# A change to a kernel

A Trainium2 kernel in Tile. Each change is traced through the code before it is run; then its result is given, and at the end why.

## The inputs

From the reference program:

~~~python
D_MODEL = 1024
BATCH = 1
SEQ = 1024
DEPTH = 2
N_MEM = 256
X_HEADS = 4
X_HEAD_DIM = 128
X_WIDTH = X_HEADS * X_HEAD_DIM
MLA_HEADS = 12
QK_NOPE = 128
QK_ROPE = 64
V_HEAD = 128
Q_LORA = 384
KV_LORA = 256
ROPE_THETA = 10000.0
MIX_WIDTH = MLA_HEADS * V_HEAD
INNER = MIX_WIDTH + X_WIDTH
RWKV_HEAD = 64
RWKV_HEADS = MIX_WIDTH // RWKV_HEAD
DECAY_LORA = 64
ICLR_LORA = 64
GN_EPS = 64e-5
NORM_EPS = 1e-6
Q_BLOCK = 128
N_MIXERS = 2
N_MLA = (DEPTH + 1) // 2
N_RWKV = DEPTH // 2
MLA_IN = Q_LORA + KV_LORA + QK_ROPE + X_WIDTH + INNER
RWKV_SHIFT = 3 * MIX_WIDTH + DECAY_LORA + ICLR_LORA
RWKV_IN = RWKV_SHIFT + X_WIDTH + INNER
kernel_name = 'hybrid_mla_rwkv7_memxattn_gated'
_first_inputs = setup_inputs
_narrow_inputs = setup_inputs
~~~

The reference program's inputs, by name, type and shape:

~~~text
x: float32 [1, 1024, 1024]
mem: float32 [1, 256, 1024]
positions: int32 [1, 1024]
norm_g: float32 [2, 1024]
mem_norm_g: float32 [2, 1024]
w_mem_kv: float32 [2, 1024, 1024]
w_in_mla: float32 [1, 1024, 3264]
mla_q_norm_g: float32 [1, 384]
mla_kv_norm_g: float32 [1, 256]
mla_w_uq: float32 [1, 384, 2304]
mla_w_ukv: float32 [1, 256, 3072]
w_in_rwkv: float32 [1, 1024, 7296]
rwkv_mu: float32 [1, 4736]
rwkv_w0: float32 [1, 1536]
rwkv_w2: float32 [1, 64, 1536]
rwkv_a0: float32 [1, 1536]
rwkv_a2: float32 [1, 64, 1536]
rwkv_k_k: float32 [1, 1536]
rwkv_k_a: float32 [1, 1536]
rwkv_r_k: float32 [1, 1536]
rwkv_gn_w: float32 [1, 1536]
rwkv_gn_b: float32 [1, 1536]
w_out: float32 [2, 2048, 1024]
final_g: float32 [1024]
~~~

## The kernel

This version passes the check below. Parts that the changes do not touch are left out, as marked.

~~~python
from contextlib import ExitStack
import numpy as np
import concourse.bass as bass
from concourse import mybir
F32 = mybir.dt.float32
F32R = mybir.dt.float32r
BF16 = mybir.dt.bfloat16
I32 = mybir.dt.int32
AF = mybir.ActivationFunctionType
ALU = mybir.AluOpType
AX = mybir.AxisListType
PSUM = bass.MemoryType.PSUM
DRAM = bass.MemoryType.DRAM
P = 128
T = 512
S = 1024
D = 1024
NH = 12
C0 = float(np.exp(-0.5))
S0 = (10, 10, 0)
B0 = 12
MH = (13, 14, 15, 16)
EG = 1
F0 = ((20, 4), (21, 4), (22, 4), (23, 8), (24, 13))
F1 = ((25, 12), (26, 16))
ATT_SCALE = float(192.0 ** -0.5)
MEM_SCALE = float(128.0 ** -0.5)
NEG = -1.0e30
TWO_PI = 6.283185307179586
HALF_PI = 1.5707963267948966
RC1 = 6.28125
RC2 = float(np.float32(round((TWO_PI - RC1) * 2.0**21) / 2.0**21))
RC3 = float(np.float32(TWO_PI - RC1 - RC2))
CCOL, CONES, CI, CB, CAM, CU = 0, 8, 136, 264, 392, 648
NCST = CU + 256
PNG, PMG, PFG, PQG, PKVG, PMU, PW0 = 0, 16, 32, 40, 43, 45, 82
PA0, PKK, PKA, PRK, PGW, PGB = PW0 + 12, PW0 + 24, PW0 + 36, PW0 + 48, PW0 + 60, PW0 + 72
NPRM = PW0 + 84
def interleave(*gens):
    live = [[0, n, g] for g, n in gens]
    while live:
        it = min(live, key=lambda x: (x[0] + 1) / x[1])
        it[0] += 1
        if next(it[2], "end") == "end":
            live.remove(it)
class Build:
    def __init__(self, tc, A, st):
        self.tc, self.nc, self.A = tc, tc.nc, A
        self.n = 0
        pool = lambda name, bufs, **kw: st.enter_context(tc.tile_pool(name=name, bufs=bufs, **kw))
        self.const = pool("const", 1)
        self.wp = pool("w", 4)
        self.w2p = pool("w2", 1)
        self.ws = pool("ws", 4)
        self.smp = pool("sm", 4)
        self.heap = pool("heap", 54)
        self.heap2 = pool("heap2", 12)
        self.mmp = pool("mmp", 2, space=PSUM)
        self.dram = pool("dram", 1, space=DRAM)
        self.ysp = [None, None]
        dt = lambda s: self.dram.tile([P, T], F32, tag=s, name=s)
        self.mkd = [[dt(f"mk{l}{i}") for i in range(2)] for l in range(2)]
        self.mvd = [[dt(f"mv{l}{i}") for i in range(2)] for l in range(2)]
        self.carry = [self.dram.tile([P, P], F32, tag=f"cr{p}", name=f"cr{p}") for p in range(NH)]
        self.setup()
    def name(self, s):
        self.n += 1
        return f"{s}_{self.n}"
    def g(self, shape=(P, T), dt=F32, s="g"):
        return self.heap.tile(list(shape), dt, tag="g", name=self.name(s))
    def e(self, s, dt=F32):
        return self.heap2.tile([P, T], dt, tag="e", name=self.name(s))
    def c(self, shape, dt, s):
        return self.const.tile(list(shape), dt, tag=s, name=s)
# ... lines 75 to 90 left out
    def pc(self, i):
        return self.prm[:, i : i + 1]
    def split(self, hi, lo, src):
        self.nc.scalar.copy(hi, src)
        self.nc.vector.tensor_sub(lo, src, hi.bitcast(F32))
    def split_scaled(self, src, scale, s):
        hi, lo = self.g(dt=F32R, s=s + "h"), self.g(dt=F32R, s=s + "l")
        self.nc.scalar.activation(hi[:], src, AF.Copy, scale=scale)
        self.nc.vector.scalar_tensor_tensor(lo[:], src, scale, hi[:].bitcast(F32), ALU.mult, ALU.subtract)
        return hi, lo
    def split_g(self, src, s):
        hi, lo = self.g(dt=F32R, s=s + "h"), self.g(dt=F32R, s=s + "l")
        self.split(hi[:], lo[:], src)
        return hi, lo
    def weights(self, src, cols=1024):
        nc = self.nc
        res = []
        for c in range(0, cols, T):
            n = min(T, cols - c)
            raw = self.wp.tile([P, T], F32, tag="wr", name=self.name("wr"))
            hi = self.ws.tile([P, T], F32R, tag="wh", name=self.name("wh"))
            lo = self.ws.tile([P, T], F32R, tag="wl", name=self.name("wl"))
            nc.sync.dma_start(raw[:, :n], src[:, c : c + n])
            nc.scalar.copy(hi[:, :n], raw[:, :n])
            nc.gpsimd.tensor_sub(lo[:, :n], raw[:, :n], hi[:, :n].bitcast(F32))
            res.append((hi, lo))
        return res
    def mm3(self, ps, a, b, start, stop):
        mm = self.nc.tensor.matmul
        mm(ps, a[0], b[0], start=start, stop=False)
        mm(ps, a[0], b[1], start=False, stop=False)
        mm(ps, a[1], b[0], start=False, stop=stop)
    def mmt(self):
        return self.mmp.tile([P, T], F32, tag="mm", name=self.name("mm"))
    def gemm(self, ps, w, x, K, cw=128):
        per = T // cw
        for k in range(K):
            hi, lo = w[k // per]
            o = (k % per) * cw
            self.mm3(ps, (hi[:, o : o + cw], lo[:, o : o + cw]), x[k], k == 0, k == K - 1)
    def squares(self, acc, x, N=T):
        nc = self.nc
        if acc is None:
            acc = self.g(s="sqa")
            nc.scalar.activation(acc[:, :N], x, AF.Square)
        else:
            sq = self.g(s="sqb")
            nc.scalar.activation(sq[:, :N], x, AF.Square)
            nc.vector.tensor_add(acc[:, :N], acc[:, :N], sq[:, :N])
        return acc
    def rstd(self, acc, width, aux, N=T):
        nc = self.nc
        ps = aux()
        nc.tensor.matmul(ps[:, :N], self.ones, acc[:, :N], start=True, stop=True)
        std = self.g(s="std")
        nc.scalar.activation(std[:, :N], ps[:, :N], AF.Sqrt, bias=self.eps_n, scale=1.0 / width)
        r = self.g(s="rstd")
        nc.vector.reciprocal(r[:, :N], std[:, :N])
        return r
    def normed(self, x, gcol, r, N=T):
        t = self.g(s="nrm")
        self.nc.vector.scalar_tensor_tensor(t[:, :N], x, self.pc(gcol), r[:, :N], ALU.mult, ALU.mult)
        return t
    def mem_norm(self, l, aux):
        nc, A = self.nc, self.A
        raw = []
        for i in range(4):
            t = self.g(s="memr")
            nc.sync.dma_start(t[:], A["memT"][:, i * T : (i + 1) * T])
            raw.append(t)
        half = lambda k: raw[k // 2][:, (k % 2) * 256 : (k % 2) * 256 + 256]
        acc = None
        for k in range(8):
            acc = self.squares(acc, half(k), 256)
        r = self.rstd(acc, D, aux, 256)
        ms = []
        for i in range(4):
            t = self.g(s="mn")
            for j in range(2):
                k = 2 * i + j
                nc.vector.scalar_tensor_tensor(
                    t[:, j * 256 : j * 256 + 256], half(k), self.pc(PMG + l * 8 + k), r[:, :256], ALU.mult, ALU.mult
                )
            hi, lo = self.split_g(t[:], "m")
            for j in range(2):
                ms.append((hi[:, j * 256 : j * 256 + 256], lo[:, j * 256 : j * 256 + 256]))
        return ms
    def mem_kv(self, l, ms):
        nc, A = self.nc, self.A
        mk, mv = [], []
        for h in range(4):
            if h % 2 == 0:
                mk.append(self.g([P, 2, 256], s="mk"))
            w = self.weights(A["wmk"][l, h])
            ps = self.mmt()
            self.gemm(ps[:, :256], w, ms, 8)
            nc.scalar.copy(mk[-1][:, h % 2, :], ps[:, :256])
        for cb in range(2):
            ws = self.weights(A["wmv"][l, cb, 0]) + self.weights(A["wmv"][l, cb, 1])
            ps = self.mmt()
            for mb in range(2):
                for k in range(8):
                    hi, lo = ws[k // 2]
                    o = (k % 2) * 256
                    m = tuple(x[:, mb * P : mb * P + P] for x in ms[k])
                    self.mm3(
                        ps[:, mb * 256 : mb * 256 + 256], m, (hi[:, o : o + 256], lo[:, o : o + 256]), k == 0, k == 7
                    )
            t = self.g(s="mv")
            nc.scalar.copy(t[:], ps[:])
            mv.append(t)
        for i, t in enumerate(mk):
            nc.sync.dma_start(self.mkd[l][i][:].rearrange("p (h m) -> p h m", h=2), t[:])
        for i, t in enumerate(mv):
            nc.sync.dma_start(self.mvd[l][i][:], t[:])
    def softmax(self, segs, out=None):
        nc = self.nc
        sm = self.smp.tile([P, 8], F32, tag="sm", name=self.name("sm"))
        n = len(segs)
        for i, (ps, own, _) in enumerate(segs):
            nc.vector.tensor_reduce(sm[:, i : i + 1], ps[:, :own], AX.X, ALU.max, negate=True)
# ... lines 212 to 221 left out
        for p, (ps, own, _) in zip(out, segs):
            nc.vector.tensor_scalar_mul(p[:, :own], p[:, :own], sm[:, 4:5])
        return out
    def mem_attn(self, l, h, q, s_tile, pt_tile, o_tile):
        nc = self.nc
        raw = self.g(s="mkr")
        nc.sync.dma_start(raw[:, :256], self.mkd[l][h // 2][:, h % 2 * 256 : h % 2 * 256 + 256])
        src = self.mvd[l][h // 2][:].rearrange("p (b c) -> p b c", b=2)[:, :, h % 2 * P : h % 2 * P + P]
        nc.sync.dma_start(raw[:, 256:].rearrange("p (b c) -> p b c", b=2), src)
        k = self.g(dt=F32R, s="mks")
        self.split(k[:, :256], k[:, 256:], raw[:, :256])
        k = (k[:, :256], k[:, 256:])
        v = self.g([P, 2, 2, P], F32R, s="mvs")
        self.split(v[:, 0], v[:, 1], raw[:, 256:].rearrange("p (b c) -> p b c", b=2))
        pr = []
        for j in range(4):
# ... lines 238 to 244 left out
        for mb in range(2):
            pt = pt_tile()
            for j in range(4):
                nc.tensor.transpose(pt[:, j * P : j * P + P], pr[j][:, mb * P : mb * P + P], self.ident)
            hl = self.split_g(pt[:], "mpt")
            self.mm3(ps_o[:], (v[:, 0, mb, :], v[:, 1, mb, :]), (hl[0][:], hl[1][:]), mb == 0, mb == 1)
        return ps_o
    def out_proj(self, l, hf, xin, fin, ring, tile, groups=((12, 16), (0, 4), (4, 8), (8, 12)), direct=None):
        nc, A = self.nc, self.A
        xs, acc = [], None
        for k0, k1 in groups:
            raw, ys = [], []
            for k in range(k0, k1):
                t = direct(k) if direct else None
                if t is None:
                    t = self.g(s="yr")
                    nc.sync.dma_start(t[:], self.ysp[l][k][hf][:])
                raw.append(t)
            for t in raw:
                hi, lo = ring(s="yh", dt=F32R), ring(s="yl", dt=F32R)
                self.split(hi[:], lo[:], t[:])
                ys.append((hi[:], lo[:]))
            n = (k1 - k0) * P
            for m in range(8):
                if k0 == groups[0][0]:
                    xs.append(self.g(s="xr"))
                    nc.sync.dma_start(xs[m][:], xin(m, hf))
                o = m % 2 * T + k0 % 4 * P
                ws = self.weights(A["wo"][l, k0 // 4, m // 2][:, o : o + n], n)
                ps = tile()
                self.gemm(ps[:], ws, ys, k1 - k0)
                nc.vector.tensor_add(xs[m][:], ps[:], xs[m][:])
                if k0 == groups[-1][0]:
                    acc = self.squares(acc, xs[m][:])
                    fin(m, xs[m], acc)
                yield
    def norm_split(self, xs, acc, gcol, aux, second=0):
        nc = self.nc
        r = self.rstd(acc, D, aux)
        for k, x in enumerate(xs):
            nc.vector.scalar_tensor_tensor(x[:], x[:], self.pc(gcol + k), r[:], ALU.mult, ALU.mult)
            hi, lo = ((self.e if k < second else self.g)(s=s, dt=F32R) for s in ("xnh", "xnl"))
            self.split(hi[:], lo[:], x[:])
            yield hi[:], lo[:]
    def layer0(self):
        nc, A, tc = self.nc, self.A, self.tc
        with ExitStack() as st:
            pool = lambda name, bufs, **kw: st.enter_context(tc.tile_pool(name=name, bufs=bufs, **kw))
            lp = pool("l0", 1)
            psb = pool("l0b", 3, space=PSUM)
            pst = pool("l0t", 2, space=PSUM)
            pso = pool("l0o", 1, space=PSUM)
            b_tile = lambda: psb.tile([P, T], F32, tag="b", name=self.name("b"))
            t_tile = lambda: pst.tile([P, T], F32, tag="pt", name=self.name("pt"))
            o_tile = lambda: pso.tile([P, T], F32, tag="po", name=self.name("po"))
            tl = lambda shape, dt, s: lp.tile(list(shape), dt, tag=s, name=s)
            xn, rx = [], []
            def load_x(hf):
                raws = [self.g(s="x") for _ in range(8)]
                for k, t in enumerate(raws):
                    nc.sync.dma_start(t[:], A["xT"][k * P : k * P + P, hf * T : hf * T + T])
                yield
                acc, xs = None, []
                xn.append(xs)
                for k, t in enumerate(raws):
                    hi, lo, g = self.g(dt=F32R, s="xh"), self.g(dt=F32R, s="xl"), self.pc(PNG + k)
                    nc.scalar.activation(hi[:], t[:], AF.Copy, scale=g)
                    nc.vector.scalar_tensor_tensor(lo[:], t[:], g, hi[:].bitcast(F32), ALU.mult, ALU.subtract)
                    acc = self.squares(acc, t[:])
                    xs.append((hi[:], lo[:]))
                    if k == 7:
                        rx.append(self.rstd(acc, D, b_tile))
                    yield
            def proj(i, hfs=(0, 1)):
                w = self.weights(A["wu0"][i])
                res = []
                for hf in hfs:
                    ps = self.mmt()
                    self.gemm(ps[:], w, xn[hf], 8)
                    t = self.e("u")
                    nc.vector.tensor_mul(t[:], ps[:], rx[hf][:])
                    res.append(t)
                return res
            raw = [[None] * 6 for _ in range(2)]
            def low(hf):
                for i in range(6):
                    w = self.weights(A["wu0"][i])
                    ps = self.mmt()
                    self.gemm(ps[:], w, xn[hf], 8)
                    t = raw[hf][i] = self.e("c")
                    nc.scalar.copy(t[:], ps[:])
                    nc.vector.tensor_mul(t[:], t[:], rx[hf][:])
                    yield
            def lora(i0, n, gcol, hf, alloc):
                acc = None
                for t in raw[hf][i0 : i0 + n]:
                    acc = self.squares(acc, t[:])
                r = self.rstd(acc, n * P, b_tile)
                res = []
                for i, t in enumerate(raw[hf][i0 : i0 + n]):
                    nc.vector.scalar_tensor_tensor(t[:], t[:], self.pc(gcol + i), r[:], ALU.mult, ALU.mult)
                    hi, lo = (alloc(f"c{x}{i0 + i}{hf}") for x in "hl")
                    self.split(hi[:], lo[:], t[:])
                    res.append((hi[:], lo[:]))
                return res
            cos, sin = tl([P, S], F32, "cos"), tl([P, S], F32, "sin")
            def tables(hf):
                pi = self.heap.tile([P, T], I32, tag="g", name=self.name("pos"))
                nc.sync.dma_start(pi[:], A["pos"][:, hf * T : hf * T + T].broadcast_to([P, T]))
                ang, n = self.g(s="ang"), self.g(s="rn")
                nc.vector.tensor_copy(ang[:], pi[:])
                nc.vector.tensor_scalar_mul(ang[:], ang[:], self.col(0))
                nc.vector.tensor_scalar_mul(n[:], ang[:], 1.0 / TWO_PI)
                ni = self.heap.tile([P, T], I32, tag="g", name=self.name("ni"))
                nc.vector.tensor_copy(ni[:], n[:])
                nc.vector.tensor_copy(n[:], ni[:])
                for rc in (RC1, RC2, RC3):
                    nc.vector.scalar_tensor_tensor(ang[:], n[:], -rc, ang[:], ALU.mult, ALU.add)
                for sg in (1.0, -1.0):
                    nc.vector.tensor_scalar(n[:], ang[:], sg, TWO_PI / 2, ALU.mult, ALU.is_gt)
                    nc.vector.scalar_tensor_tensor(ang[:], n[:], -sg * TWO_PI, ang[:], ALU.mult, ALU.add)
                nc.vector.tensor_scalar(ang[:], ang[:], 3.1415925, -3.1415925, ALU.min, ALU.max)
                sl = slice(hf * T, hf * T + T)
                nc.scalar.activation(sin[:, sl], ang[:], AF.Sin)
                nc.vector.tensor_scalar_mul(sin[:, sl], sin[:, sl], self.col(4))
                nc.vector.scalar_tensor_tensor(n[:], ang[:], -1.0, ang[:], ALU.mult, ALU.max)
                nc.scalar.activation(cos[:, sl], n[:], AF.Sin, bias=self.col(3), scale=-1.0)
            def rope(q, hf):
                sl = slice(hf * T, hf * T + T)
                sw, t = self.g(s="rs"), self.g(s="rt")
                for b in range(4):
                    nc.sync.dma_start(sw[32 * b : 32 * b + 32, :], q[32 * (b ^ 1) : 32 * (b ^ 1) + 32, :])
                nc.vector.tensor_mul(t[:], q[:], cos[:, sl])
                nc.gpsimd.tensor_mul(sw[:], sw[:], sin[:, sl])
                nc.vector.tensor_add(t[:], t[:], sw[:])
                return t
            idb, msk = tl([P, P], BF16, "idb"), tl([P, P], BF16, "msk")
            self.ysp[0] = [[self.dram.tile([P, T], F32, tag=f"y0_{k}_{hf}", name=f"y0_{k}_{hf}") for hf in range(2)] for k in range(16)]
            gsp = [[self.dram.tile([P, T], F32, tag=f"g0_{k}_{hf}", name=f"g0_{k}_{hf}") for hf in range(2)] for k in range(16)]
            cq, ckv, kr = [], [], []
            def lows(hf):
                cq.append(lora(0, 3, PQG, hf, lambda s: tl([P, T], F32R, s)))
                yield
                ckv.append(lora(3, 2, PKVG, hf, lambda s: self.g(dt=F32R, s=s)))
                yield
                kr.append(self.split_g(rope(raw[hf][5], hf)[:], "kr"))
                yield
            for _ in load_x(0):
                pass
            later = load_x(1)
            next(later)
            steps = low(0)
            next(steps)
            next(steps)
            nc.sync.dma_start(self.cst[:, CI:], A["cst"][:, CI:])
            nc.vector.tensor_copy(idb[:], self.ident)
            nc.gpsimd.memset(msk[:], 0.0)
            nc.gpsimd.affine_select(
                out=msk[:], in_=msk[:], pattern=[[-1, P]], compare_op=ALU.is_ge, fill=NEG, base=0, channel_multiplier=1
            )
            interleave((later, 8), (steps, 4))
            def gate(m):
                res = proj(10 + m)
                for t in res:
                    nc.scalar.activation(t[:], t[:], AF.Silu)
                return res
            def mem_heads():
                for h in range(4):
                    qs = [self.split_scaled(t[:], MEM_SCALE, "qm") for t in proj(6 + h)]
                    yield
                    gates = gate(12 + h)
                    yield
                    for hf in range(2):
                        q = (qs[hf][0][:], qs[hf][1][:])
                        po = self.mem_attn(0, h, q, b_tile, t_tile, o_tile)
                        y = self.g(s="y")
                        nc.vector.tensor_mul(y[:], po[:], gates[hf][:])
                        nc.sync.dma_start(self.ysp[0][12 + h][hf][:], y[:])
                        yield
            def gates():
                for m in range(12):
                    for hf, t in enumerate(gate(m)):
                        nc.sync.dma_start(gsp[m][hf][:], t[:])
                    yield
            tables(0)
            steps = low(1)
            interleave((steps, 3), (lows(0), 3))
            ms, early = [], gates()
            def memory():
                ms.extend(self.mem_norm(0, b_tile))
                yield
                tables(1)
                yield
            interleave((steps, 3), (memory(), 2))
            for _ in range(2):
                next(early)
            self.mem_kv(0, ms)
            interleave((mem_heads(), 16), (early, 10), (lows(1), 9))
            heads = [dict() for _ in range(NH)]
            def project(h):
                hp, hd = h // 2, heads[h]
                rot = []
                if h % 2 == 0:
                    w = self.weights(A["wuq"][12 + hp], 384)
                    hd["qr"], heads[h + 1]["qr"] = [], []
                    for hf in range(2):
                        ps = self.mmt()
                        self.gemm(ps[:], w, cq[hf], 3)
                        q = self.g(s="rq")
                        nc.scalar.activation(q[:], ps[:], AF.Copy, scale=ATT_SCALE)
                        rot.append(rope(q, hf))
                        yield
                hd["qn"], hd["kn"] = [], []
                w = self.weights(A["wuq"][h], 384)
                for hf in range(2):
                    ps = self.mmt()
                    self.gemm(ps[:], w, cq[hf], 3)
                    hd["qn"].append(self.split_scaled(ps[:], ATT_SCALE, "qn"))
                    yield
                w = self.weights(A["wkn"][h], 256)
                for hf in range(2):
                    ps = self.mmt()
                    self.gemm(ps[:], w, ckv[hf], 2)
                    hd["kn"].append(self.split_g(ps[:], "kn"))
                    yield
                for t in rot:
                    a, b = self.g(dt=F32R, s="qsa"), self.g(dt=F32R, s="qsb")
                    nc.scalar.copy(a[0:64, :], t[0:64, :])
                    nc.scalar.copy(b[64:128, :], t[64:128, :])
                    nc.vector.tensor_sub(a[64:128, :], t[0:64, :], a[0:64, :].bitcast(F32))
                    nc.vector.tensor_sub(b[0:64, :], t[64:128, :], b[64:128, :].bitcast(F32))
                    hd["qr"].append(a)
                    heads[h + 1]["qr"].append(b)
                if h % 2 == 0:
                    w = self.weights(A["wv"][hp], 512)[0]
                    hd["v"] = heads[h + 1]["v"] = []
                    for tb in range(4):
                        ps = self.mmt()
                        for j in range(2):
                            t0 = (tb % 2 * 2 + j) * P
                            for k in range(2):
                                c = ckv[tb // 2][k]
                                self.mm3(
                                    ps[:, j * 256 : j * 256 + 256],
                                    (c[0][:, t0 : t0 + P], c[1][:, t0 : t0 + P]),
                                    (w[0][:, k * 256 : k * 256 + 256], w[1][:, k * 256 : k * 256 + 256]),
                                    k == 0,
                                    k == 1,
                                )
                        hd["v"].append(self.split_g(ps[:], "v"))
                        yield
            def scores(h, gq):
# ... lines 497 to 500 left out
                for j in range(2):
# ... lines 502 to 506 left out
                    for kh in range((nk + T - 1) // T):
# ... lines 508 to 510 left out
                        kn = hd["kn"][kh]
                        ps = b_tile()
                        o = ps[:, :n]
                        mm(o, qh, kn[0][:, :n], start=True, stop=False)
                        mm(o, qh, kn[1][:, :n], start=False, stop=False)
                        mm(o, ql, kn[0][:, :n], start=False, stop=False)
                        mm(o, qs, kr[kh][0][:, :n], start=False, stop=False)
                        last = k0 + full == nk
                        mm(o, qs, kr[kh][1][:, :n], start=False, stop=not last)
                        if last:
                            mm(ps[:, own - k0 - P : own - k0], idb[:], msk[:], start=False, stop=True)
                        segs.append((ps, min(T, own - k0), full))
                    res.append(self.softmax(segs, [self.e("p") for _ in segs]))
                return res
            def values(h, gq, pr):
                hd = heads[h]
# ... lines 527 to 531 left out
                for kb2 in range(nk // 256):
                    pt = t_tile()
                    for i in range(2):
                        for j in range(2):
                            o, kb = i * 256 + j * P, kb2 * 2 + i
                            src = pr[j][kb // 4][:, kb % 4 * P : kb % 4 * P + P]
                            nc.tensor.transpose(pt[:, o : o + P], src, self.ident)
                    hl = self.split_g(pt[:], "pt")
                    for i in range(2):
                        kb = kb2 * 2 + i
# ... lines 542 to 554 left out
            def attend():
                tasks = [(h, gq) for h in range(NH) for gq in range(4)]
                ahead = 2
                prs = [scores(*t) for t in tasks[:ahead]]
                for i, t in enumerate(tasks):
                    if i + ahead < len(tasks):
                        prs.append(scores(*tasks[i + ahead]))
                    yield
                    values(*t, prs[i])
                    yield
            for _ in project(0):
                pass
            for _ in project(1):
                pass
            att = attend()
            for h in range(NH):
                nxt = project(h + 2) if h + 2 < NH else iter(())
                for i in range(8):
                    next(att)
                    next(nxt, None)
                for _ in nxt:
                    pass
    def layer1(self, x1, first, second):
        nc, A, tc = self.nc, self.A, self.tc
        with ExitStack() as st:
            pool = lambda name, bufs, **kw: st.enter_context(tc.tile_pool(name=name, bufs=bufs, **kw))
# ... lines 581 to 587 left out
            a_tile = lambda: psa.tile([P, T], F32, tag="a", name=self.name("a"))
            b_tile = lambda: psb.tile([P, T], F32, tag="b", name=self.name("b"))
            c_tile = lambda: psc.tile([P, T], F32, tag="c", name=self.name("c"))
            y_tile = lambda: psy.tile([P, T], F32, tag="y", name=self.name("y"))
            x_tile = lambda: psx.tile([P, T], F32, tag="x", name=self.name("mm"))
            tl = lambda shape, dt, s: lp.tile(list(shape), dt, tag=s, name=s)
            rmask = tl([P, T], BF16, "rmask")
            nc.gpsimd.memset(rmask[:], 1.0)
            nc.gpsimd.memset(rmask[:].rearrange("p (c t) -> p c t", t=64)[:, :, 0:1], 0.0)
            prev = tl([P, 37], F32, "prev")
            nc.vector.memset(prev[:], 0.0)
            ARs = [tl([P, 8, 256], F32, f"AR{i}") for i in range(3)]
            XTs = [tl([P, 8, 64], F32, f"XT{i}") for i in range(2)]
            U2 = tl([P, 4, P], F32, "U2")
            for t in ARs + XTs + [U2]:
                nc.gpsimd.memset(t[:], 0.0)
            self.ysp[1] = [[self.dram.tile([P, T], F32, tag=f"y1_{k}_{hf}", name=f"y1_{k}_{hf}") for hf in range(2)] for k in range(16)]
            am = self.cst[:, CAM : CAM + 256]
            env = dict(rmask=rmask, am=am, ip=ip, a_tile=a_tile, b_tile=b_tile, c_tile=c_tile, y_tile=y_tile)
            xns, twa = [None, None], [tl([P, T], F32R, f"twa{i}") for i in range(2)]
            items = [dict(AR=ARs[i % 3], XT=XTs[i % 2], U2=U2, p=i % NH, hf=i // NH, twa=twa) for i in range(2 * NH)]
            def proj(i, hf, tile=self.mmt):
                w = self.weights(A["wu1"][i])
                ps = tile()
                self.gemm(ps[:], w, xns[hf], 8)
                return ps
            def shifted(i, hf):
                ps = proj(i, hf)
                t = self.g(s="u")
                nc.scalar.activation(t[:], ps[:], AF.Copy, scale=self.omu[:, i : i + 1])
                mu = self.pc(PMU + i)
                nc.vector.scalar_tensor_tensor(t[:, 1:], ps[:, : T - 1], mu, t[:, 1:], ALU.mult, ALU.add)
                pv = prev[:, i : i + 1]
                nc.vector.scalar_tensor_tensor(t[:, 0:1], pv, mu, t[:, 0:1], ALU.mult, ALU.add)
                if hf == 0:
                    nc.vector.tensor_copy(pv, ps[:, T - 1 :])
                return t
            def begin(hf):
                def load(k):
                    t = self.g(s="x1")
                    nc.sync.dma_start(t[:], x1(k, 1))
                    return t
                xs = first[0][0] if hf == 0 else map(load, range(8))
                xns[hf] = []
                for x in self.norm_split(xs, first[hf][1], PNG + 8, a_tile, 6 * hf):
                    xns[hf].append(x)
                    yield
            def low_rank(hf):
                wa, (tw, ta) = shifted(36, hf), twa
                nc.scalar.activation(wa[0:64, :], wa[0:64, :], AF.Tanh)
                nc.scalar.copy(tw[0:64, :], wa[0:64, :])
                nc.scalar.copy(ta[64:128, :], wa[64:128, :])
                nc.vector.tensor_sub(tw[64:128, :], wa[0:64, :], tw[0:64, :].bitcast(F32))
                nc.vector.tensor_sub(ta[0:64, :], wa[64:128, :], ta[64:128, :].bitcast(F32))
            def gate(m, hf, tile=self.mmt):
                ps = proj(41 + m, hf, tile)
                sg = self.g(s="sg")
                nc.scalar.activation(sg[:], ps[:], AF.Silu)
                return sg
            def gated(m, hf, mix, sg):
                nc.vector.tensor_mul(sg[:], mix, sg[:])
                nc.sync.dma_start(self.ysp[1][m][hf][:], sg[:])
            def project(i):
                d = items[i]
                for j, n in enumerate("rkv"):
                    d[n] = shifted(12 * j + d["p"], d["hf"])
                    yield
            def early_gates(*its):
                for i in its:
                    items[i]["sg"] = gate(items[i]["p"], items[i]["hf"])
                    yield
            def scan(i):
                d = items[i]
                if "sg" not in d:
                    d["sg"] = gate(d["p"], d["hf"])
                    yield
                yield from self.scan(d, env)
                nc.sync.dma_start(self.ysp[1][d["p"]][d["hf"]][:], d["sg"][:])
                yield
            def mem_head(h, hf):
                ps = proj(37 + h, hf, x_tile)
                q = self.split_scaled(ps[:], MEM_SCALE, "qm")
                yield
                sg = gate(12 + h, hf, x_tile)
                yield
                po = self.mem_attn(1, h, (q[0][:], q[1][:]), a_tile, a_tile, x_tile)
                gated(12 + h, hf, po[:], sg)
            def finish(hf):
                res = [[], None]
                def fin(m, t, acc):
                    res[0].append(t)
                    res[1] = acc
                groups = ((12, 16), (0, 4), (4, 8)) + (((8, 12),) if hf == 0 else ((8, 10), (10, 11), (11, 12)))
                direct = lambda k: items[NH + k]["sg"] if hf == 1 and 8 <= k < 12 else None
                yield from self.out_proj(1, hf, x1, fin, self.g, lambda: (self.mmt if now[0] >= N else x_tile)(), groups, direct)
                r = self.rstd(res[1], D, self.mmt)
                for m, x in enumerate(res[0]):
                    nc.vector.scalar_tensor_tensor(x[:], x[:], self.pc(PFG + m), r[:], ALU.mult, ALU.mult)
                    nc.sync.dma_start(A["out"][m * P : m * P + P, hf * T : hf * T + T], x[:])
                yield
            def part(gen, n):
                for _ in range(n):
                    next(gen, None)
                    yield
            N, now = 2 * NH, [0]
            stages = [(project, 4), (lambda i: self.prep(items[i], env), 18), (lambda i: self.invert(items[i], env), 13), (scan, 13)]
            extra = {}
            add = lambda step, gen, n: extra.setdefault(step, []).append((gen, n + 1))
            for step, n in enumerate(S0):
                add(step, part(second, n), n)
            halves = [finish(0), finish(1)]
            for h in range(4):
                add(8 + h, mem_head(h, 0), 3)
# ... lines 701 to 704 left out
            for step, n in F0:
                add(step, part(halves[0], n), n)
            for step, n in F1:
                add(step, part(halves[1], n), n)
            interleave((part(second, B0), B0), (begin(0), 8))
            low_rank(0)
            other = begin(1)
            add(NH - 1, part(other, 6), 6)
            for step in range(N + 3):
                now[0] = step
                if step == NH:
                    for _ in other:
                        pass
                gens = []
                for i, (f, n) in reversed(list(enumerate(stages))):
                    if 0 <= step - i < N:
                        gens.append((f(step - i), n))
                interleave(*gens, *extra.get(step, []))
                if step == NH:
                    low_rank(1)
            for g in halves:
                for _ in g:
                    pass
    def prep(self, d, env):
        p, r, k, v, AR = (d[x] for x in ("p", "r", "k", "v", "AR"))
# ... lines 730 to 732 left out
        mm = nc.tensor.matmul
        V, G, ACT = nc.vector, nc.gpsimd, nc.scalar
        ck = lambda t: t[:].rearrange("p (c t) -> p c t", t=64)
        w2, wh, wl = (self.w2p.tile([P, 256], dt, tag=s, name=self.name(s)) for s, dt in (("w2", F32), ("w2h", F32R), ("w2l", F32R)))
# ... lines 737 to 751 left out
        n = self.smp.tile([P, 8], F32, tag="n", name=self.name("n"))
# ... lines 753 to 778 left out
        f = self.smp.tile([P, 16], F32, tag="f", name=self.name("f"))
# ... lines 780 to 789 left out
        BK = [self.g([P, 4, P], s="BK") for _ in range(2)]
        SAV, BKT, AM = [], [], []
# ... lines 792 to 829 left out
        sysd = self.dram.tile([2, 16, 32, 32], F32, tag=f"sys{p % 2}", name=self.name("sysd"))
# ... lines 831 to 842 left out
    def invert(self, d, env):
        XT, U2, inv, sysd = (d[x] for x in ("XT", "U2", "inv", "sysd"))
        A21 = inv[0:32]
        ip, b_tile = env["ip"], env["b_tile"]
        nc = self.nc
        mm = nc.tensor.matmul
        V, G, ACT = nc.vector, nc.gpsimd, nc.scalar
        As = ip.tile([P, 32, 32], F32, tag="As", name=self.name("As"))
# ... lines 851 to 854 left out
        U = ip.tile([P, 32, 8], F32, tag="U", name=self.name("U"))
        tmp = ip.tile([P, 32, 8], F32, tag="tmp", name=self.name("tmp"))
        E = V
# ... lines 858 to 870 left out
        for ih in range(2):
            yield
            ps = b_tile()
            for i in range(4):
                nc.tensor.transpose(ps[0:32, i * P : i * P + P], U[:, :, ih * 4 + i], self.ident)
# ... lines 876 to 887 left out
        for hd in range(2):
            r0 = hd * 64
            for b in range(2):
# ... lines 891 to 893 left out
                )
        ps = b_tile()
        for g4 in range(4):
            mm(
# ... lines 898 to 904 left out
        for q in range(4):
            ACT.copy(
                M1[32 * q : 32 * q + 32], ps[32 * q : 32 * q + 32, :].rearrange("p (g f) -> p g f", f=P)[:, :, 32 * q : 32 * q + 32]
            )
        ps = b_tile()
        for g4 in range(4):
            mm(ps[0:32, g4 * P : g4 * P + P], M1[:, g4, :], U2[:, g4, :], start=True, stop=True)
# ... lines 912 to 914 left out
    def scan(self, d, env):
        p, hf, AR, XT, f, SAV, BKT, AM, bonus = (d[x] for x in ("p", "hf", "AR", "XT", "f", "SAV", "BKT", "AM", "bonus"))
        c_tile, y_tile = env["c_tile"], env["y_tile"]
        nc = self.nc
        mm = nc.tensor.matmul
        V, G, ACT = nc.vector, nc.gpsimd, nc.scalar
        ck = lambda t: t[:].rearrange("p (c t) -> p c t", t=64)
        S0 = self.g([P, 4, P], s="S0")
        cur = S0[:, 0, :]
        if hf == 0:
            G.memset(cur, 0.0)
# ... lines 926 to 928 left out
        Y = self.g([P, 4, P], s="yT")
        for i in range(2):
            py = y_tile()
            for j in range(4):
# ... lines 933 to 937 left out
                gm = self.smp.tile([P, P], F32, tag="gm", bufs=2, name=self.name("gm"))
# ... lines 939 to 948 left out
                sc = self.smp.tile([P, P], F32, tag="sc", bufs=3, name=self.name("sc"))
                ACT.activation(sc[:], cur, AF.Copy, scale=fc)
                cur = S0[:, (c + 1) % 4, :]
                V.scalar_tensor_tensor(cur, pn[:, :P], fc, sc[:], ALU.mult, ALU.add)
                if c == 7 and hf == 0:
                    nc.sync.dma_start(self.carry[p][:], cur)
                yield
            src = py[:].rearrange("p (a c f) -> p a c f", a=2, c=2)
            for b in range(2):
                for hd in range(2):
                    ACT.copy(
                        Y[b * 64 : b * 64 + 64, 2 * i : 2 * i + 2, hd * 64 : hd * 64 + 64],
                        src[hd * 64 : hd * 64 + 64, :, b, hd * 64 : hd * 64 + 64],
                    )
        yg = Y[:].rearrange("p i (h v) -> p (i h) v", h=2)
        m = self.smp.tile([P, 16], F32, tag="m", name=self.name("m"))
        wide = lambda x: x.unsqueeze(2).broadcast_to([P, 8, 64])
        V.tensor_reduce(m[:, 0:8], yg, AX.X, ALU.add)
        V.scalar_tensor_tensor(yg, wide(m[:, 0:8]), -1.0 / 64, yg, ALU.mult, ALU.add)
        ys = self.g([P, 8, 64], s="ys")
        ACT.activation(ys[:], yg, AF.Square)
        V.tensor_reduce(m[:, 8:16], ys[:], AX.X, ALU.add)
        ACT.activation(m[:, 8:16], m[:, 8:16], AF.Sqrt, bias=self.eps_g, scale=1.0 / 64)
        V.reciprocal(m[:, 8:16], m[:, 8:16])
        G.tensor_tensor(out=yg, in0=yg, in1=wide(m[:, 8:16]), op=ALU.mult)
        ps = y_tile()
        for i in range(4):
            nc.tensor.transpose(ps[:, i * P : i * P + P], Y[:, i, :], self.ident)
        sg = d["sg"]
        V.scalar_tensor_tensor(bonus[:], ps[:], self.pc(PGW + p), bonus[:], ALU.mult, ALU.add)
        V.scalar_tensor_tensor(sg[:], bonus[:], self.pc(PGB + p), sg[:], ALU.add, ALU.mult)
def trunk(tc, A):
    with ExitStack() as st:
        b = Build(tc, A, st)
        nc = b.nc
        b.layer0()
        x1d = [[b.dram.tile([P, T], F32, tag=f"x1_{m}_{hf}", name=f"x1_{m}_{hf}") for hf in range(2)] for m in range(8)]
        xT = lambda m, hf: A["xT"][m * P : m * P + P, hf * T : hf * T + T]
        x1 = lambda m, hf: x1d[m][hf][:]
        first = [[[], None], [[], None]]
        def keep(hf):
            def fin(m, t, acc):
                nc.sync.dma_start(x1(m, hf), t[:])
                first[hf][0].append(t)
                first[hf][1] = acc
            return fin
        halves = [b.out_proj(0, hf, xT, keep(hf), b.e, b.mmt) for hf in range(2)]
        def memory():
            ms = b.mem_norm(1, b.mmt)
            yield
            yield
            b.mem_kv(1, ms)
            yield
        interleave((halves[0], 32), (memory(), 5))
        b.layer1(x1, first, halves[1])
def host_constants():
    f = np.float32
    c = np.zeros((P, NCST), f)
    i = np.arange(P)
    c[:, CI : CI + P] = np.eye(P)
    c[:, CONES : CONES + P] = 1.0
    blk = (i[:, None] // 64 == i[None, :] // 64).astype(f)
    c[:, CB : CB + P] = blk
    s, t = i % 64, i % 64
    c[:, CAM : CAM + P] = s[:, None] < t[None, :]
    c[:, CAM + P : CAM + 256] = s[:, None] <= t[None, :]
    u = np.zeros((P, 32, 8), f)
    for p in range(P):
        for n in range(8):
            u[p, 4 * n + p % 4, n] = 1.0
    c[:, CU : CU + 256] = u.reshape(P, 256)
    freq = np.power(10000.0, (-np.arange(0, 64, 2, dtype=f) / f(64)).astype(np.float64)).astype(f)
    c[:, CCOL] = np.tile(freq, 4)
    c[:, CCOL + 1] = 1e-6
    c[:, CCOL + 2] = 64e-5
    c[:, CCOL + 3] = HALF_PI
    c[:, CCOL + 4] = np.where(i % 64 < 32, -1.0, 1.0)
    return c
def layout(inp):
    a = {k: np.asarray(v) for k, v in inp.items()}
    con = np.ascontiguousarray
    def blocks(w, cw=128):
        K, N = w.shape[0] // P, w.shape[1] // cw
        return con(w.reshape(K, P, N, cw).transpose(2, 1, 0, 3).reshape(N, P, K * cw))
    d = {}
    d["xT"] = con(a["x"][0].T)
    d["memT"] = con(a["mem"][0].T.reshape(8, P, 256).transpose(1, 0, 2).reshape(P, 2048))
    d["pos"] = con(a["positions"].reshape(1, S))
    eo = np.concatenate([np.arange(0, 64, 2), np.arange(1, 64, 2)])
    w = a["w_in_mla"][0]
    cols = np.concatenate([np.arange(640), 640 + eo, 640 + eo, np.arange(704, 3264)])
    d["wu0"] = blocks(w[:, cols])
    w = a["mla_w_uq"][0].reshape(384, NH, 192)
    nope = w[:, :, :128].reshape(384, NH * P)
    rope = w[:, :, 128:][:, :, eo].reshape(384, NH * 64)
    d["wuq"] = blocks(np.concatenate([nope, rope], axis=1))
    w = a["mla_w_ukv"][0].reshape(256, NH, 256)
    d["wkn"] = blocks(w[:, :, :128].reshape(256, NH * P))
    d["wv"] = blocks(w[:, :, 128:].reshape(256, NH * P), 256)
# ... lines 1048 to 1053 left out
    w2, a2 = (a["rwkv_" + n][0].reshape(64, NH, P).transpose(1, 0, 2) for n in ("w2", "a2"))
# ... lines 1055 to 1059 left out
    d["cst"] = host_constants()
    return d
def kernel(**inputs):
    import concourse.bacc as bacc
# ... lines 1064 to 1067 left out
    for name, a in layout(inputs).items():
        key = f"in_{name}_dram"
        arrays[key] = a
        aps[name] = nc.dram_tensor(key, a.shape, mybir.dt.from_np(a.dtype), kind="ExternalInput").ap()
    aps["out"] = nc.dram_tensor("out_0_dram", (D, S), F32, kind="ExternalOutput").ap()
    with tile.TileContext(nc) as tc:
        trunk(tc, aps)
    r = run_bass_kernel_spmd(nc, [arrays], core_ids=[0])
    return np.ascontiguousarray(r.results[0]["out_0_dram"].T).reshape(1, S, D)
~~~

## The check

Each version is built for the chip and then run in the instruction-level simulator with its race detector on. The run must end, and the outputs must be finite and agree with the reference within bounds. A version can fail by a data race, a semaphore race, a deadlock, NaN or inf, wrong values, a read of memory that it has not written, or a refusal by the build. The simulator fills memory that was never written with NaN and refuses most reads of bytes that still belong to an earlier tile. Tile gives a tile its slot at its first write; tiles of one tag take their slots in the order in which the code first writes them, while other ready work may be reordered; a deadlock over slots is found when the kernel is built. The race detector takes semaphore waits and drains, with what follows from them, as order. Queue order serves between TensorE's matmuls and transposes, except in the row-tile case below; on another engine it does not order a compute instruction's write after an earlier compute instruction's read, whatever the distance. It also counts as data races, when nothing orders them, two engines on one PSUM bank and 32-partition quadrant, reads included; two matmuls from different row tiles of one tiling mode into one bank and quadrant; and two Pool instructions in which different Q7 cores both read or both write the same 16 partitions, the cores being counted from each operand's start partition. A wait on an engine's compute instruction covers its earlier compute instructions. Most reads of SBUF or PSUM bytes last written under another tensor's name are refused, padding included.

## Change 1, to the kernel above

~~~diff
--- before.py
+++ after.py
@@ -17,8 +17,8 @@
 D = 1024
 NH = 12
 C0 = float(np.exp(-0.5))
-S0 = (10, 10, 0)
-B0 = 12
+S0 = (8,8,8)
+B0 = 8
 MH = (13, 14, 15, 16)
 EG = 1
 F0 = ((20, 4), (21, 4), (22, 4), (23, 8), (24, 13))
@@ -151,7 +151,7 @@
         t = self.g(s="nrm")
         self.nc.vector.scalar_tensor_tensor(t[:, :N], x, self.pc(gcol), r[:, :N], ALU.mult, ALU.mult)
         return t
-    def mem_norm(self, l, aux):
+    def mem_load(self, aux):
         nc, A = self.nc, self.A
         raw = []
         for i in range(4):
@@ -162,8 +162,9 @@
         acc = None
         for k in range(8):
             acc = self.squares(acc, half(k), 256)
-        r = self.rstd(acc, D, aux, 256)
-        ms = []
+        return half, self.rstd(acc, D, aux, 256)
+    def mem_norm(self, l, half, r):
+        nc, ms = self.nc, []
         for i in range(4):
             t = self.g(s="mn")
             for j in range(2):
@@ -429,17 +430,21 @@
             tables(0)
             steps = low(1)
             interleave((steps, 3), (lows(0), 3))
-            ms, early = [], gates()
+            mem, ms, early = [], [], gates()
             def memory():
-                ms.extend(self.mem_norm(0, b_tile))
+                mem.extend(self.mem_load(b_tile))
+                ms.append(self.mem_norm(0, *mem))
                 yield
                 tables(1)
                 yield
             interleave((steps, 3), (memory(), 2))
             for _ in range(2):
                 next(early)
-            self.mem_kv(0, ms)
-            interleave((mem_heads(), 16), (early, 10), (lows(1), 9))
+            self.mem_kv(0, ms[0])
+            ms.append(self.mem_norm(1, *mem))
+            next(early)
+            self.mem_kv(1, ms[1])
+            interleave((mem_heads(), 16), (early, 9), (lows(1), 9))
             heads = [dict() for _ in range(NH)]
             def project(h):
                 hp, hd = h // 2, heads[h]
@@ -993,13 +998,8 @@
                 first[hf][1] = acc
             return fin
         halves = [b.out_proj(0, hf, xT, keep(hf), b.e, b.mmt) for hf in range(2)]
-        def memory():
-            ms = b.mem_norm(1, b.mmt)
-            yield
-            yield
-            b.mem_kv(1, ms)
-            yield
-        interleave((halves[0], 32), (memory(), 5))
+        for _ in halves[0]:
+            pass
         b.layer1(x1, first, halves[1])
 def host_constants():
     f = np.float32
~~~

### Trace

1. The diff, hunk by hunk.
 - `S0` goes from (10, 10, 0) to (8,8,8) and `B0` from 12 to 8: pacing of `second`, the half-1 output projection of layer 0, in layer 1.
 - `mem_norm` is split. `mem_load(aux)` loads four `memr` tiles, sums squares and returns `half` and the `rstd` tile. `mem_norm(l, half, r)` scales, splits and returns `ms`. Tiles have tag "g" of `heap`, 54 slots.
 - In layer 0, `memory()` calls both, then `tables(1)`. After `mem_kv(0, ms[0])` come `mem_norm(1, *mem)`, a third `next(early)` and `mem_kv(1, ms[1])`. The pace of `early` is 9.
 - `trunk` loses its `memory()` generator; `halves[0]` is run through alone.

2. `S0`/`B0`. `out_proj` yields once per m for each of four groups: 4 × 8 = 32. Before: 12 + 10 + 10 + 0 = 32. Now: 8 + 8 + 8 + 8 = 32, spread over the `begin(0)` interleave and steps 0, 1, 2. `begin(1)` reads `x1(k, 1)` through `part(other, 6)` at step NH − 1 = 11, after step 2. The `keep(1)` stores are traced before those reads. This closes.

3. The names. `half` is a lambda over `raw`, so returning it keeps `raw` reachable. `mem.extend(...)` of a pair gives `mem = [half, r]`, and `self.mem_norm(0, *mem)` passes l, half, r. `ms.append` makes `ms[0]` a list of eight (hi, lo) pairs, as `gemm(..., ms, 8)` indexes. `mem_norm` uses `self.pc`, `self.split_g` and `nc`, all defined. Gains at `PMG + l*8 + k` run from 16 to 31, and `PFG` is 32. `mkd[1]`, `mvd[1]` are written by `mem_kv(1)` in layer 0 and read by `mem_attn(1, ...)` later. No bad index.

4. The gates. `gates()` yields 12 times; two `next` calls, then one more, leave 9, and `interleave` runs every generator to its end anyway. Gate tiles are tag "e", 12 slots: `raw[1]` holds 6 until `lows(1)`, and each gate takes 2, freed after its store. Closes.

5. Tag "g" live across the new code. `mem` now keeps four raw tiles and `r` until `mem_norm(1)`. Does `heap` still have room? The standing tiles when `memory()` starts:
 - `load_x` for two halves: 8 × (hi, lo) × 2 = 32 in `xn`, read by every later `proj`, including the mem heads and gates.
 - `rx[0]`, `rx[1]`, from `rstd`, tag "g": 2. Sum 34.
 - `lows(0)` ran to its end in `interleave((steps, 3), (lows(0), 3))`. `cq` uses `tl`, so it is not counted. `ckv` uses `lambda s: self.g(...)`: 2 × (hi, lo) = 4. Sum 38.
 - `kr.append(self.split_g(...))`: 2. Sum 40.
 Earlier `x`, `sqa`, `sqb`, `std`, `ang`, `rs`, `rt` tiles have had their last reader. `raw[hf]` is tag "e". So 40 of 54 are held.

6. `mem_load`: raw takes 4 (44), `sqa` 1, `sqb` in passing, `std`, `rstd`. After it: 40 + 4 + 1 = 45. First trip of `mem_norm(0)`: `mn`, hi, lo, giving 48, back to 47 once `mn` is split. Middle trip, i = 2: 49 + 3 = 52, then 51. Last trip, i = 3: 51 + 3 = 54, then 53 after `mn` goes. It just fits. In the version before, raw[i] died with trip i and `r` with the last, so the end was 48.

7. Next in tag order is `tables(1)`, traced inside the same `memory()` before `mem_kv(0, ms[0])`. `pi = self.heap.tile([P, T], I32, tag="g", ...)` is first written by its DMA: slot 54 of 54. Then `nc.vector.tensor_copy(ang[:], pi[:])` is the first write of `ang`, also tag "g": a 55th. `pi` has its only reader in this very instruction, so it cannot go first. Before the change this point stood at 48, with `pi`, `ang`, `n`, `ni` making 52.

8. Can any of the 54 be released without a later "g" tile? Tiles of one tag are first written in code order, so every "g" tile after `ang` waits behind it.
 - Mem raw and `r` (5): last readers are `scalar_tensor_tensor` in `mem_norm(1)`, and they write a new `mn` tile, tag "g", after `ang`. Blocked.
 - `ms[0]` (8): read by the `mem_kv(0)` matmuls. Those need `mmt` tiles, 2 slots. Heads 0 and 1 could run ahead, but `nc.scalar.copy(mk[-1][:, h % 2, :], ...)` writes `mk`, tag "g", after `ang`. The third `mmt` tile never gets a slot, so heads 2, 3 and the values do not run, and all eight tiles stay.
 - `xn` and `rx` (34): last readers are the `proj` calls of the mem heads and gates. Only the early gates traced before `mem_kv(0)` have `mmt` tiles ahead of the blocked ones; the rest are behind in the "mm" order. Blocked.
 - `ckv[0]` (4): read in `project`, through `mmt` tiles behind those same ones. Blocked.
 - `kr[0]` (2): read by `scores` together with `qs`, `qh` and keys from `project`, whose "g" tiles come later. Blocked.
 - `pi` (1): waits on `ang` itself.

9. Is some counted tile perhaps not real? `split_g` allocates two with `self.g`; `rstd` returns `r` from `self.g(s="rstd")`; the I32 tiles share `tag="g"` by name. The 32 in `xn` are `self.g(dt=F32R, s="xh")` and "xl". Setup is partly left out; anything it held in "g" would only raise the count. The need at this point is at least 55 against 54.

10. Remaining places. `mem_kv(0)` with mem still held would need 53 plus `mk` tiles; the store of `mk[0]` could be issued early once ready, so that spot alone would not lock. `mem_norm(1)` would follow with `ms[0]` released: 45 + 9 = 54 at most. In `trunk`, dropping `memory()` removes users only; DRAM reads of `mkd[1]` still follow their writes. Those come after the stall.

11. Weighing. The pacing, names, gate count and DRAM order close. The lengthened life of raw and `r` across `tables(1)` fills `heap` with 53 tiles before `pi`, and `ang` then waits for a slot whose release depends on tiles ordered after it. This needs no particular timing, and such a cycle over slots is found when the kernel is built. The forecast is a deadlock.

Verdict before the run: it deadlocks (chance of passing: 4 in 100).

### Result

The version deadlocked.

~~~text
DeadlockException: Deadlock detected!
Tile U_2566_11686 (needed by I-11688, InstTensorCopy from kernel.py::863) is waiting for a slot of tag 'U' of pool 'l1i' (bufs=1); all of that tag's slots are held by U_2438_11066.
Tile w2_2550_11629 (needed by I-11632, InstDMACopy from kernel.py::742) is waiting for a slot of tag 'w2' of pool 'w2' (bufs=1); all of that tag's slots are held by w2_2430_11048.
Tile w2h_2431_11049 (needed by I-11052, InstTensorCopy from kernel.py::743) is waiting for a slot of tag 'w2h' of pool 'w2' (bufs=1); all of that tag's slots are held by w2h_2328_10607.
Tile ang_218_981 (needed by I-983, InstTensorCopy from kernel.py::356) is waiting for a slot of tag 'g' of pool 'heap' (bufs=54); all of that tag's slots are held by ch30_150_732, ch40_152_737, cl30_151_733, cl40_153_738, krh_164_790, krl_165_791, memr_190_914, memr_191_916, memr_192_918, memr_193_920, mh_206_954, mh_209_961, mh_212_968, mh_215_975, ml_207_955, ml_210_962, ml_213_969, ml_216_976, pos_217_979, rstd_110_547, rstd_204_949, rstd_35_264, xh_102_529, xh_105_536, xh_12_211, xh_15_218, xh_18_225, xh_21_232, xh_24_239, xh_27_246, xh_30_253, xh_60_368, xh_63_374, xh_74_421, xh_77_428, x [cut]
Tile mm_263_1231 (needed by I-1232, InstMatmult from kernel.py::120) is waiting for a slot of tag 'mm' of pool 'mmp' (bufs=2); all of that tag's slots are held by mm_248_1154, mm_255_1192.
Tile wh_272_1296 (needed by I-1299, InstTensorCopy from kernel.py::114) is waiting for a slot of tag 'wh' of pool 'ws' (bufs=4); all of that tag's slots are held by wh_258_1220, wh_261_1226, wh_265_1258, wh_268_1264.
Tile wr_285_1370 (needed by I-1373, InstDMACopy from kernel.py::113) is waiting for a slot of tag 'wr' of pool 'w' (bufs=4); all of that tag's slots are held by wr_271_1295, wr_274_1301, wr_277_1307, wr_280_1313.
If the tiles on a line above must be live at the same time, raise bufs= for their tag or give some of them another tag.
  line 1073, in kernel: with tile.TileContext(nc) as tc:
~~~

## Trying a fix

Step 7 found it: ang_218_981 of tables(1) is the 55th "g" tile; pos_217_979, memr_190_914 to memr_193_920 and rstd_204_949 are among the holders. Step 8 covers the wait of mm_263_1231 behind mm_248_1154 and mm_255_1192. The holder list is cut.

~~~diff
--- before.py
+++ after.py
@@ -433,8 +433,8 @@
             mem, ms, early = [], [], gates()
             def memory():
+                tables(1)
+                yield
                 mem.extend(self.mem_load(b_tile))
                 ms.append(self.mem_norm(0, *mem))
-                yield
-                tables(1)
                 yield
             interleave((steps, 3), (memory(), 2))
~~~

tables(1) now starts at 40 held tiles and peaks at 44. mem_norm(0) then peaks at 54 and leaves 53. The first mk takes slot 54; each later mk or mv needs an earlier one stored, which depends on no later "g" tile. mem_norm(1) can use slots released by ms[0]. The margin is nil, and layer 1 now carries second through step 2 beside partly printed stages, so a hidden slot fault remains possible. Chance of passing: 77 in 100.

The patched version passed the check.

The run confirms that calling `tables(1)` before `mem_load` removes the build deadlock and that no second fault was hidden; the patched version was not run on a chip. It bears out that the `mk` and `mv` tiles get slots when `mem_kv(0)` starts at 53 held tiles, and that `S0` and `B0` as changed pass. Two counts before the run were too high. `pi` dies with its copy into `ang`, before `n` and `ni` are first written, so `tables(1)` needs 43 slots and not 44. Only `mk[1]` needs an earlier tile stored: the `mv` matmuls can finish without a slot of tag "g", and they release the eight tiles of `ms[0]`. The patch cures the fault for the check. Every part of the change stays; only the head start of the memory loads and of `mem_norm(0)` over the table build in code order is given up. By the count, calling `tables(1)` just after `tables(0)` would be another place; that was not run.

## Why change 1 failed

The deciding rule comes from the stated check: tiles of one tag get their slots at first write, in code order, so a tile keeps its slot behind a blocked first write of that tag when its last reader is that write, or needs, itself or through what it waits for, a tile of the tag that is first written later. In the kernel before the change, the memory tiles and their `rstd` died inside `mem_norm`, and `tables(1)` met 48 held tiles.

On a chip. The build stops while the instructions are being ordered, so no program exists and nothing reaches a chip.

The trace in hindsight. The forecast was right, and by the true cause. Step 7 decided it, and step 8's chain is borne out by the message. Step 7's 52 for the version before counts `pi` beside `n` and `ni`, though it is dead by then; 51 are live at most. Step 10's 54 is only a loose bound: each `memr` tile dies before its trip's `hi` is first written, so `mem_norm(1)` from 45 peaks at 49 once `ms[0]` and the `mk` and `mv` tiles are gone. Step 10 also held that an `mk` tile at the top of the heap would not lock; the patched version runs through that place and passes. Step 9's doubt about the left-out part of `setup` is settled as far as the message goes: no setup tile is among the holders it shows.

To carry over. When a split helper lets its inputs be used a second time, recount the live tiles of the shared tag at every later first write before that second use, including unrelated code such as a table build traced between the two.
